# Reordered start-up of the seven-product FFN quads: activation rounds of pair 0, staging buffers and their counts, first weight loads, and form loads in the down phase

A Trainium2 kernel in raw Bass, reviewed for correctness before it was run.

## The reference

~~~python
import jax, jax.numpy as jnp
from jax import lax
import numpy as np
D_MODEL = 2048
BATCH = 1
SEQ = 512
DEPTH = 1
DEC_BATCH = 8
DEC_SEQ = 8
PAST_LEN = 4096
PAGE_SIZE = 128
D_MIX = D_MODEL
HEAD_DIM = 128
A_WIDTH = D_MIX // 2
A_HEADS = A_WIDTH // HEAD_DIM
B_WIDTH = D_MIX - A_WIDTH
B_GROUPS = B_WIDTH // HEAD_DIM
CHUNK = 128
CONV_W = 3
D_FF = ((8 * D_MODEL) // 3 + 255) // 256 * 256
IN_COLS = 2 * A_WIDTH + 3 * B_WIDTH
EPS = 1e-6
kernel_name = "hybrid_chunk_sgu_shortconv_convffn_step"
def rmsnorm(x, g):
    xf = x.astype(jnp.float32)
    xf = xf * lax.rsqrt(jnp.mean(xf * xf, axis=-1, keepdims=True) + EPS)
    return (xf * g.astype(jnp.float32)).astype(x.dtype)
def group_rmsnorm(y, g, n_groups):
    shp = y.shape
    yf = y.astype(jnp.float32).reshape(shp[:-1] + (n_groups, shp[-1] // n_groups))
    yf = yf * lax.rsqrt(jnp.mean(yf * yf, axis=-1, keepdims=True) + EPS)
    return (yf.reshape(shp) * g.astype(jnp.float32)).astype(y.dtype)
def causal_dwconv(z, prev, w, b):
    T = z.shape[1]
    zc = jnp.concatenate([prev.astype(z.dtype), z], axis=1)
    out = b.astype(z.dtype) + sum(w[k].astype(z.dtype) * zc[:, k:k + T] for k in range(CONV_W))
    return out, zc[:, T:]
def chunk_sgu(v, w_s, b_s):
    Bn, T, _ = v.shape
    L = min(T, CHUNK)
    n = -(-T // CHUNK)
    pad = n * L - T
    vp = jnp.pad(v, ((0, 0), (0, pad), (0, 0)))
    vr = vp.reshape(Bn, n, L, A_HEADS, HEAD_DIM)
    mask = jnp.tril(jnp.ones((L, L), dtype=bool))
    ws = w_s[:, :L, :L]
    ws = jnp.where(mask[None], ws, jnp.zeros_like(ws)).astype(v.dtype)
    bias = b_s[:, :L].T.astype(v.dtype)[None, None, :, :, None]
    mixed = jnp.einsum('hij,bcjhd->bcihd', ws, vr) + bias
    return mixed.reshape(Bn, n * L, A_WIDTH)[:, :T]
def layer(x, mix_prev, ffn_prev, norm_mix_g, w_in, sgu_norm_g, w_s, b_s,
          conv_mix_w, conv_mix_b, out_norm_a_g, out_norm_b_g, w_out,
          norm_ffn_g, w_gate, w_up, conv_ffn_w, conv_ffn_b, w_down):
    h = rmsnorm(x, norm_mix_g)
    p = h @ w_in
    o1, o2, o3, o4 = A_WIDTH, 2 * A_WIDTH, 2 * A_WIDTH + B_WIDTH, 2 * A_WIDTH + 2 * B_WIDTH
    u = jax.nn.gelu(p[..., :o1])
    v = rmsnorm(jax.nn.gelu(p[..., o1:o2]), sgu_norm_g)
    bg, cg, xb = p[..., o2:o3], p[..., o3:o4], p[..., o4:]
    y_a = u * chunk_sgu(v, w_s, b_s)
    zc, new_mix = causal_dwconv(cg * xb, mix_prev, conv_mix_w, conv_mix_b)
    y_b = bg * zc
    y = jnp.concatenate([group_rmsnorm(y_a, out_norm_a_g, A_HEADS),
                         group_rmsnorm(y_b, out_norm_b_g, B_GROUPS)], axis=-1)
    x = x + y @ w_out
    h = rmsnorm(x, norm_ffn_g)
    gate, new_ffn = causal_dwconv(h @ w_gate, ffn_prev, conv_ffn_w, conv_ffn_b)
    x = x + (jax.nn.silu(gate) * (h @ w_up)) @ w_down
    return x, new_mix, new_ffn, v
def setup_inputs(seed: int = 0) -> dict:
    key = jax.random.key(seed)
    ks = jax.random.split(key, 24)
    f32 = jnp.float32
    nrm = lambda k, s, sc=1.0: (jax.random.normal(k, s, f32) * sc)
    gain = lambda k, s: 1.0 + 0.1 * jax.random.normal(k, s, f32)
    return {
        "x_prompt": nrm(ks[0], (BATCH, SEQ, D_MODEL)),
        "x_sample": nrm(ks[1], (DEC_BATCH, DEC_SEQ, D_MODEL)),
        "state_conv_mix": nrm(ks[2], (DEPTH, DEC_BATCH, CONV_W - 1, B_WIDTH)),
        "state_conv_ffn": nrm(ks[3], (DEPTH, DEC_BATCH, CONV_W - 1, D_FF)),
        "norm_mix_g": gain(ks[4], (DEPTH, D_MODEL)),
        "w_in": nrm(ks[5], (DEPTH, D_MODEL, IN_COLS), D_MODEL ** -0.5),
        "sgu_norm_g": gain(ks[6], (DEPTH, A_WIDTH)),
        "w_s": nrm(ks[7], (DEPTH, A_HEADS, CHUNK, CHUNK), CHUNK ** -0.5),
        "b_s": gain(ks[8], (DEPTH, A_HEADS, CHUNK)),
        "conv_mix_w": nrm(ks[9], (DEPTH, CONV_W, B_WIDTH), CONV_W ** -0.5),
        "conv_mix_b": nrm(ks[10], (DEPTH, B_WIDTH), 0.01),
        "out_norm_a_g": gain(ks[11], (DEPTH, A_WIDTH)),
        "out_norm_b_g": gain(ks[12], (DEPTH, B_WIDTH)),
        "w_out": nrm(ks[13], (DEPTH, D_MIX, D_MODEL), D_MIX ** -0.5),
        "norm_ffn_g": gain(ks[14], (DEPTH, D_MODEL)),
        "w_gate": nrm(ks[15], (DEPTH, D_MODEL, D_FF), D_MODEL ** -0.5),
        "w_up": nrm(ks[16], (DEPTH, D_MODEL, D_FF), D_MODEL ** -0.5),
        "conv_ffn_w": nrm(ks[17], (DEPTH, CONV_W, D_FF), CONV_W ** -0.5),
        "conv_ffn_b": nrm(ks[18], (DEPTH, D_FF), 0.01),
        "w_down": nrm(ks[19], (DEPTH, D_FF, D_MODEL), D_FF ** -0.5),
        "final_norm_g": gain(ks[20], (D_MODEL,)),
    }
def reference(x_prompt, x_sample, state_conv_mix, state_conv_ffn,
              norm_mix_g, w_in, sgu_norm_g, w_s, b_s, conv_mix_w, conv_mix_b,
              out_norm_a_g, out_norm_b_g, w_out, norm_ffn_g, w_gate, w_up,
              conv_ffn_w, conv_ffn_b, w_down, final_norm_g):
    xp, xs = x_prompt, x_sample
    mix_p, ffn_p, mix_s, ffn_s, v_s = [], [], [], [], []
    for l in range(DEPTH):
        params = (norm_mix_g[l], w_in[l], sgu_norm_g[l], w_s[l], b_s[l],
                  conv_mix_w[l], conv_mix_b[l], out_norm_a_g[l], out_norm_b_g[l], w_out[l],
                  norm_ffn_g[l], w_gate[l], w_up[l], conv_ffn_w[l], conv_ffn_b[l], w_down[l])
        zero_mix = jnp.zeros((xp.shape[0], CONV_W - 1, B_WIDTH), xp.dtype)
        zero_ffn = jnp.zeros((xp.shape[0], CONV_W - 1, D_FF), xp.dtype)
        xp, nm, nf, _ = layer(xp, zero_mix, zero_ffn, *params)
        mix_p.append(nm)
        ffn_p.append(nf)
        xs, nm, nf, vrows = layer(xs, state_conv_mix[l], state_conv_ffn[l], *params)
        mix_s.append(nm)
        ffn_s.append(nf)
        v_s.append(vrows)
    y_prompt = rmsnorm(xp, final_norm_g)
    y_sample = rmsnorm(xs, final_norm_g)
    new_conv_mix_prompt = jnp.stack(mix_p)
    new_conv_ffn_prompt = jnp.stack(ffn_p)
    new_conv_mix_sample = jnp.stack(mix_s)
    new_conv_ffn_sample = jnp.stack(ffn_s)
    new_chunk_v_sample = jnp.stack(v_s)
    return (y_prompt, y_sample, new_conv_mix_prompt, new_conv_ffn_prompt,
            new_conv_mix_sample, new_conv_ffn_sample, new_chunk_v_sample)
_drawn_inputs = setup_inputs
def setup_inputs(seed=0):
    import zlib
    import numpy as np
    out = dict(_drawn_inputs(seed))
    spreads = {}
    factors = {'conv_mix_b': 8.0, 'conv_ffn_b': 8.0}
    for name, (base, spread) in spreads.items():
        noise = np.random.default_rng([zlib.crc32(name.encode()), seed]).standard_normal(out[name].shape)
        drawn = base * np.exp(spread * noise) if base else spread * noise
        out[name] = __import__('jax').numpy.asarray(drawn.astype(out[name].dtype))
    for name, factor in factors.items():
        out[name] = (out[name] * factor).astype(out[name].dtype)
    return out
~~~

## The kernel before

This version passed the check below.

Parts that the change does not touch are left out, as marked.

~~~python
from contextlib import ExitStack
import concourse.bass as bass
from concourse import mybir
F32 = mybir.dt.float32
F32R = mybir.dt.float32r
ALU = mybir.AluOpType
ACT = mybir.ActivationFunctionType
ds = bass.ds
P = 128
def build_layer(nc, x_prompt, x_sample, state_conv_mix, state_conv_ffn, norm_mix_g, w_in, sgu_norm_g,
                w_s, b_s, conv_mix_w, conv_mix_b, out_norm_a_g, out_norm_b_g, w_out, norm_ffn_g,
                w_gate, w_up, conv_ffn_w, conv_ffn_b, w_down, final_norm_g,
                y_prompt, y_sample, new_mix_prompt, new_ffn_prompt, new_mix_sample, new_ffn_sample,
                new_chunk_v):
    _, SEQ, DM = x_prompt.shape
    NB, NS, _ = x_sample.shape
    FF = w_gate.shape[2]
    AW = sgu_norm_g.shape[1]
    assert w_s.shape[2] == P and AW % P == 0 and conv_mix_b.shape[1] == AW and DM == 2 * AW
    SAMP = NB * NS
    T = SEQ + SAMP
    HALF = T // 2
    KT = DM // P
    HEADS = AW // P
    TB = SEQ // P
    FT = FF // P
    PK = KT // 2
    PJ = KT // 2
    STD = 2
    PAIRS = FT // 2
    VISITS = KT // 2
    CHUNKS = ((0, 3), (3, 3), (6, 4), (10, 4), (14, 4), (18, 4))
    LAST_V = VISITS * (len(CHUNKS) - 1)
    X2_CHUNK = 2
    LATE_ROUNDS = {25: 1, 27: 2, 29: 3}
    JM = 4
    IN_TILES = w_in.shape[2] // P
    IN_PIECES = 2 * IN_TILES
    G0 = IN_PIECES + 2 * KT
    NQ = 7
    N0 = G0 + 4 * STD + NQ * (4 - STD)
    N_LAST = N0 + NQ * (FT - 5)
    D0 = N0 + NQ * (FT - 4)
    ZP = 2 + SEQ + NB * (2 + NS)
    CV = ZP - 2
    ROWS = 2 + 2 * NB
    EPS = 1e-6
    ctx = ExitStack()
    with ctx:
        def psum(name, shape):
            return ctx.enter_context(nc.psum_tensor(name, shape, F32))
        def sem(name):
            return ctx.enter_context(nc.semaphore(name))
        base = -(-nc.sbuf_base // 32) * 32
        ARENA = 212800
        ctx.enter_context(nc.sbuf_tensor("arena", [P, ARENA // 4], F32))
# ... lines 57 to 68 left out
        X = sb("X", [P, KT, T])
# ... lines 70 to 94 left out
        FORM = 2 * PJ * HALF * 4
# ... lines 96 to 144 left out
        SLOT = JM * 2 * HALF * 4
# ... lines 146 to 164 left out
        G_MIX, G_FFN, G_FIN, G_SGU, G_OUT, MIX_W, MIX_B = 0, 16, 32, 48, 56, 72, 96
        ps = psum("ps", [P, 8, 512])
        def pair(p, half):
            return ps[:, 2 * p + half, 0:HALF]
        def xq(js, e, half):
            return X[:, :, :].rearrange("p (j e) (h t) -> p j e h t", e=2, h=2)[:, js, e, half, :]
        def xqr(js, e, half):
            return Xr[:, :, :].rearrange("p (j e) (h t) -> p j e h t", e=2, h=2)[:, js, e, half, :]
        T_BANK, SSQ_BANK, MIX_BANK = 4, 5, 6
# ... lines 174 to 284 left out
        scratch = nc.dram_tensor("xT_scratch", [P, KT * T], F32).ap()
# ... lines 286 to 294 left out
        x2_scratch = nc.dram_tensor("x2_scratch", [P, KT * T], F32).ap()
        act_scratch = nc.dram_tensor("act_scratch", [P, NQ * PAIRS * T], F32).ap()
# ... lines 297 to 303 left out
            n = visit(v)[1]
            return down_s0[:, 0:n] if v == 0 else down_s[:, v % 2, 0:n]
        def down_form(v, k):
            n = visit(v)[1]
            e, odd = ((0, 0), None, (1, 0), (0, 0), (1, 0), (1, 1), (0, 1))[k] or (0, 0)
            return down_sum(v) if k == 1 else down_buf(v)[:, 0:n, e, odd, :]
        def quad_form(t):
            return (raw[:, 1], raw[:, 0], raw_e[:, :, :], raw_e[:, :, :], raw[:, 1], raw_d[:, :, :], raw[:, 0])[t]
        def act_stage(j, r):
            own = r == 2 and not (isinstance(j, int) and j in (0, PAIRS - 1))
            return (stage_b if own else stage)[:, 0:1 if r == 3 else 2], own
        def act_round(r):
            return ((ue[:, 0:2, :], slice(0, 2)), (ue[:, 0:5:4, :], slice(2, 5, 2)),
                    (ue[:, 1:3, :], slice(3, 7, 3)), (ue[:, 0:1, :], slice(5, 6)))[r]
        def first_piece(i, u):
            return i * (4 * NQ) + (N0 - 4 * NQ + NQ * u)
        def banks(v):
            if v < LAST_V:
                b = 4 * (v % 2)
# ... lines 323 to 327 left out
        def _(sp):
            def load(q, c, src, first=False):
                if not first:
                    sp.wait_ge(lo_ready, q - 1)
                dst = raw[:, c % 2]
                if len(src.shape) == 3 and src.shape[2] != P:
                    dst = dst.rearrange("p (k j) c -> p k (j c)", k=4)
                sp.dma_start(dst, src).then_inc(raw_landed[c % 2], 16)
            def col(w, n, half):
                return w[0][half * PK * P:(half + 1) * PK * P, ds(n * P, P)].rearrange("(k p) c -> p k c", p=P)
# ... lines 338 to 366 left out
                tile2(w_gate, f, G0 + 4 * f)
                tile2(w_up, f, G0 + 4 * f + 2)
            def quad_loads(i, u, first=False):
                n, f = first_piece(i, u), i * 4 + u
                def part(w, e, dst, landed):
                    sp.dma_start(dst, wpart(w, f, e)).then_inc(landed, 16)
                if first:
                    sp.wait_ge(lo_ready, n - 1)
                    part(w_gate, 0, raw[:, 0], raw_landed[0])
                    sp.wait_ge(b12_read, 1)
                    part(w_up, 0, raw_c[:, :, :], c_landed)
                    part(w_up, 1, raw_d[:, :, :], d_landed)
                    sp.wait_ge(lo_ready, n)
                    part(w_gate, 1, raw[:, 1], raw_landed[1])
                else:
                    sp.wait_ge(sum_done, i * 16 + (u * 4 - 4 * STD))
                    part(w_up, 0, raw_c[:, :, :], c_landed)
                    sp.wait_ge(lo_ready, n - 2)
                    part(w_gate, 1, raw[:, 1], raw_landed[1])
                    sp.wait_ge(lo_ready, n - 1)
                    part(w_up, 1, raw_d[:, :, :], d_landed)
                    sp.wait_ge(lo_ready, n)
                    part(w_gate, 0, raw[:, 0], raw_landed[0])
            quad_loads(0, 2, first=True)
            quad_loads(0, 3)
            with sp.Fori(1, FT // 4) as i:
                for u in range(4):
                    quad_loads(i, u)
            for v in range(VISITS * len(CHUNKS)):
                f0, n, g = visit(v)
                if v == 0:
                    sp.wait_ge(stage_b_out, 16 * (PAIRS - 2))
                    sp.wait_ge(sum_done, 4 * (FT - STD) - 1)
                elif v == 1:
                    sp.wait_ge(form_landed[1], 16)
                sp.wait_ge(lo_ready, N_LAST + 4 if v == 0 else D0 if v == 1 else D0 + NQ * (v - 1))
                sp.dma_start(down_buf(v)[:, 0:n].rearrange("p j e n c -> p (j e) (n c)"),
                             w_down[0][2 * f0 * P:2 * (f0 + n) * P, g * 2 * P:(g + 1) * 2 * P].rearrange(
                                 "(k p) c -> p k c", p=P)).then_inc(down_landed[v % 2], 16)
            for n in range(2):
                sp.wait_ge(out_a, n + 1)
# ... lines 408 to 417 left out
        def _(pool):
# ... lines 419 to 515 left out
            def store_act(j, r):
# ... lines 517 to 519 left out
                g.dma_start(act_forms[:, to, ds(j, 1), :].rearrange("p t a s -> p t (a s)"),
                            st.bitcast(F32).rearrange("p n s t -> p n (s t)")
                            ).then_inc(stage_b_out if own else act_stored, 16)
            def pads_ffn(f):
                conv_pads(f + HEADS, ffn_state(f))
# ... lines 525 to 557 left out
            quad_after_odd(FT - 2, PAIRS - 2)
            def load_form(k, *free):
                f0, n = CHUNKS[k // NQ]
                pool.wait_ge(*free)
# ... lines 562 to 568 left out
            def sums13(v):
                pool.wait_ge(down_landed[v % 2], 16 * (v // 2 + 1))
                if v == 1:
                    pool.wait_ge(piece_done, D0)
                    pool.wait_ge(s13_ready, 2)
                    pool.wait_ge(lo_ready, D0 + 3)
                g.tensor_tensor(down_sum(v), down_form(v, 6), down_form(v, 5), ALU.add).then_inc(s13_ready, 1)
                g.tensor_tensor(down_form(v, 6), down_form(v, 0), down_form(v, 6), ALU.subtract).then_inc(s13_ready, 1)
            def snap_add(v, n, ready, j, half):
                pool.wait_ge(ready, v + 1)
                xt = X[:, j, half * HALF:(half + 1) * HALF]
                g.tensor_tensor(xt, xt, snaps[:, n, :], ALU.add).then_inc(snap_added, 1)
            def fin_sum(j):
                pool.wait_ge(fsq_ready, j + 1)
                pool.wait_ge(facc_done, j + 1)
                g.tensor_tensor(facc[:, :], facc[:, :], fin_sq[j % 2][:, :], ALU.add).then_inc(facc_done, 1)
            pool.wait_ge(act_stored, 16 * 10)
            pool.wait_ge(stage_b_out, 16 * 2)
            for k, n in ((0, 1), (1, 1), (2, 2), (3, 2), (4, 3), (5, 4), (6, 3)):
                if k == 4:
                    pool.wait_ge(down_landed[0], 16)
                load_form(k, piece_done, N_LAST + n)
            store_act(PAIRS - 1, 0)
            rows_ffn(FT - 1)
            for v in range(VISITS * len(CHUNKS)):
                ch, gv = v // VISITS, v % VISITS
                if ch == X2_CHUNK + 1:
# ... lines 596 to 612 left out
                if v == 5:
                    pool.wait_ge(rows_out, 5 * 16)
                    g.memset(facc[:, :], 0.0).then_inc(facc_done, 1)
                if v >= VISITS:
                    snap_add(v, 2, u2_snap, 2 * gv, 1)
                if v > LAST_V:
                    fin_sum(2 * gv - 1)
                if 0 <= v - 1 - X2_CHUNK * VISITS < VISITS:
                    add_x2((v - 1) % VISITS, v - 1)
                if v == 1:
                    for k in (7, 8):
                        load_form(k, piece_done, N_LAST + 5)
                elif 3 <= v <= 5:
                    load_form(v + 6, lo_ready, D0 + 2 * NQ)
                if v in LATE_ROUNDS:
                    store_act(PAIRS - 1, LATE_ROUNDS[v])
                if 1 <= ch < len(CHUNKS) - 1 and gv < 5:
                    if ch == len(CHUNKS) - 2 and gv == 0:
                        pool.wait_ge(act_stored, 16 * (3 * PAIRS + 2))
                    k = NQ * (ch + 1) + gv
                    load_form(k, piece_done, D0 + NQ * (VISITS * ch - 1) + (k - 12) % NQ + 1)
                if ch < len(CHUNKS) - 1 and gv == VISITS - 1:
                    for t in (5, 6):
                        if t == 6:
                            pool.wait_ge(down_landed[(v + 2) % 2], 16 * ((v + 2) // 2 + 1))
                        load_form(NQ * (ch + 1) + t, piece_done, D0 + NQ * v + t - 4)
            fin_sum(KT - 2)
            for n in range(2):
                pool.wait_ge(out_d, n + 1)
                cols = slice(n * AW, (n + 1) * AW)
                g.dma_start(y_prompt[0][0:P, cols], out_nat[:, 0, cols]).then_inc(stored, 16)
            pool.wait_ge(out_d, 3)
            g.dma_start(y_sample.rearrange("b s d -> (b s) d"), out_nat[0:SAMP, TB, :]).then_inc(stored, 16)
            pool.wait_ge(out_d, 4)
            g.dma_start(y_prompt[0][2 * P:3 * P, :], out_nat[:, 2, :]).then_inc(stored, 16)
        @block.scalar
        def _(act):
            a = nc.scalar
            def split_hi(q, c, free=None):
                if free is not None:
                    act.wait_ge(*free)
                act.wait_ge(raw_landed[c % 2], landed(q, c))
                a.activation(w_hi[:, c % 4], raw[:, c % 2], ACT.Copy).then_inc(hi_ready, 1)
            def down_hi(m):
                v, k = m // NQ, m % NQ
                act.wait_ge(piece_done, D0 + m - 3)
                if k == 0:
                    act.wait_ge(down_landed[v % 2], 16 * (v // 2 + 1))
                elif k == 1:
                    act.wait_ge(s13_ready, 2 * v + 1)
# ... lines 663 to 667 left out
            def landed(q, c):
                return (q - c % 2) * 8 + 16
            def root(n, scale, prev):
                act.wait_ge(ssq_done, n)
                if prev is not None:
                    act.wait_ge(*prev)
                a.activation(rms[:, 0:SEQ], ps[:, SSQ_BANK, :], ACT.Sqrt, bias=eps_t, scale=scale)
                a.activation(rms[:, SEQ:T], ssq_samp, ACT.Sqrt, bias=eps_t, scale=scale).then_inc(rms_ready, 1)
# ... lines 676 to 762 left out
            with act.Fori(1, HEADS // 2) as i:
                for s in range(2):
# ... lines 765 to 771 left out
                    split2_hi(i * 4 + (2 * HEADS + 4 + 2 * s), 2 * s, i * 4 + (2 * HEADS + 1 + 2 * s))
            def tap2(k, w, b, prev):
                act.wait_ge(z_ready, k + 1)
                act.wait_ge(pads_ready, k + 1)
                if prev is not None:
                    act.wait_ge(*prev)
                a.activation(cv[:, :], zpad[:, 2:ZP], ACT.Identity, bias=b, scale=w).then_inc(tap2_done, 1)
            def group_b(i, c, first=False, last=False):
# ... lines 780 to 848 left out
            def act_hi(j, r, first=False):
                if r == 0:
                    act.wait_ge(act_sub, j * 4 + 1)
                elif r == 1:
                    act.wait_ge(act_prod, j * 2 + 2)
                else:
                    act.wait_ge(act_sub, j * 4 + (r + 1))
                st, own = act_stage(j, r)
                if own:
                    if not first:
                        act.wait_ge(stage_b_out, j * 16 - 16)
                elif isinstance(j, int) and j == 0:
                    if not first:
                        act.wait_ge(act_stored, 16 * r)
                else:
                    last = isinstance(j, int) and j == PAIRS - 1
                    act.wait_ge(act_stored, j * 48 + 16 * (r + 1 - (r == 3 and not last)))
                a.activation(st[:, :, 0, :], act_round(r)[0], ACT.Copy).then_inc(acthi_ready, 1)
            def a_landed(i, u):
                return i * 64 + (u * 16 + 16 * (G0 // 2 + 2 * STD + 1) - 16 * STD)
            def cd_landed(i, u):
                return i * 64 + (u * 16 + 16 - 16 * STD)
            def sums(i, u, k):
                return i * 16 + (u * 4 + k - 4 * STD)
            def form_hi(i, u, t):
                n = first_piece(i, u) + t
                c = (N0 + NQ * u + t) % 4
                act.wait_ge(piece_done, n - 3)
                if t < 2:
                    act.wait_ge(raw_landed[1 - t], a_landed(i, u))
                elif t == 5:
                    act.wait_ge(d_landed, cd_landed(i, u))
                else:
                    act.wait_ge(sum_done, sums(i, u, {2: 1, 3: 2, 4: 3, 6: 4}[t]))
                a.activation(w_hi[:, c], quad_form(t), ACT.Copy).then_inc(hi_ready, 1)
            def t_form_hi(dst, x, subs):
                for h in range(2):
                    js = slice(4 * h, 4 * h + 4)
                    act.wait_ge(t_sub, subs - 1 + h)
                    a.activation(dst(js), x(js), ACT.Copy).then_inc(t_hi, 1)
            def std_z(q):
                b = 4 * (q % 2)
# ... lines 891 to 901 left out
            act_hi(0, 0, first=True)
            t_form_hi(lambda js: tq[:, 1, 0, js], lambda js: xq(js, 0, 0), 4)
            form_hi(0, 2, 0)
            act.wait_ge(piece_done, G0 + 6)
            act.wait_ge(rows_saved, HEADS + 1)
            act.wait_ge(conv_done, HEADS + 1)
            std_z(1)
            tap2_ffn(1)
            form_hi(0, 2, 1)
            silu(1)
            form_hi(0, 2, 2)
            act.wait_ge(t_lo, 4)
            t_form_hi(lambda js: xqr(js, 0, 0), lambda js: xq(js, 1, 0), 6)
            act_hi(0, 1)
            def quad(i, u, prev=True, last=False):
                q = i * 4 + u
                j = i * 2 + (-1, 0, 0, 1)[u]
                n = first_piece(i, u)
                b = 4 * (u % 2)
                nxt = (i, u + 1) if u < 3 else (i + 1, 0)
                form_hi(i, u, 3)
                if prev:
                    silu(q - 1)
                else:
                    t_form_hi(lambda js: xqr(js, 1, 1), lambda js: xq(js, 0, 1), 8)
                act.wait_ge(piece_done, n + 2)
                act.wait_ge(z_ready, q + HEADS)
                a.activation(snap[:, :], ps[:, b, 0:HALF], ACT.Copy).then_inc(s1_done, 1)
                form_hi(i, u, 4)
                if prev and u % 2 == 0:
                    act_hi(j, 1)
                act.wait_ge(piece_done, n + 3)
                if u % 2 == 0:
                    act.wait_ge(act_ready, j * 4 + 2)
                act.wait_ge(act_prod, q)
                a.activation(up_sum[:, HALF:T], ps[:, b + 1, 0:HALF], ACT.Copy).then_inc(s5_done, 1)
                form_hi(i, u, 5)
                form_hi(i, u, 6)
                act_hi(j, 0 if u % 2 else 2, first=isinstance(j, int) and j == 1)
                act.wait_ge(piece_done, n + 4)
                act.wait_ge(c11_done, q - (STD - 1))
                a.activation(snap[:, :], ps[:, b, 0:HALF], ACT.Copy).then_inc(s2_done, 1)
                tap2_ffn(q)
                if last:
                    down_hi(0)
                    down_hi(1)
                else:
                    form_hi(*nxt, 0)
                    form_hi(*nxt, 1)
                act.wait_ge(piece_done, n + 6)
                a.activation(up_sum[:, 0:HALF], ps[:, b + 3, 0:HALF], ACT.Copy).then_inc(s4_done, 1)
                if last:
                    down_hi(2)
                else:
                    form_hi(*nxt, 2)
                if u % 2 == 0:
                    act_hi(j, 3)
            quad(0, 2, prev=False)
            quad(0, 3)
            for u in range(4):
                quad(1, u)
            with act.Fori(2, FT // 4 - 1) as i:
                for u in range(4):
                    quad(i, u)
            for u in range(4):
                quad(FT // 4 - 1, u, last=u == 3)
            down_hi(3)
            silu(FT - 1)
            def rows_stage():
                act.wait_ge(rows_t, 1)
                a.activation(ffn_stage[:, 0:4, :].rearrange("p n c -> p (n c)"), ps[:, 4, :], ACT.Copy)
# ... lines 973 to 995 left out
                act.wait_ge(piece_done, D0 + NQ * v + 6)
                a.activation(X[:, 2 * (v % VISITS) + 1, 0:HALF], ps[:, banks(v)[3], 0:HALF], ACT.Copy, scale=-1.0
                             ).then_inc(d_read, 1)
            def last_tile(j, read):
                act.wait_ge(bank_read, read)
                if j >= 2:
                    act.wait_ge(facc_done, j)
                else:
                    act.wait_ge(facc_done, 1)
                    act.wait_ge(act_stored, 16 * (3 * PAIRS + 2))
                a.activation(fin_sq[j % 2][:, :], X[:, j, :], ACT.Square).then_inc(fsq_ready, 1)
                if j >= 2:
                    act.wait_ge(f_t, j - 1)
                a.activation(fin_g[j % 2][:, :], X[:, j, :], ACT.Copy, scale=vecs[:, G_FIN + j:G_FIN + j + 1]).then_inc(fg_ready, 1)
            for v in range(VISITS * len(CHUNKS)):
                gv, m = v % VISITS, NQ * v
                bank_a, bank_b = banks(v)[0:2]
                if v >= 1:
                    down_hi(m + 3)
# ... lines 1015 to 1017 left out
                if v >= VISITS:
                    fill_d(v)
                down_hi(m + 4)
                bank_snap(v, 1, 1, bank_b, p5_snap)
                if v > LAST_V:
                    last_tile(2 * gv - 1, 3 * v)
                down_hi(m + 5)
                down_hi(m + 6)
                bank_snap(v, 2, 3, bank_a, u2_snap)
                if v == 2:
                    rows_stage()
                if v in LATE_ROUNDS:
                    act_hi(PAIRS - 1, LATE_ROUNDS[v])
                more = v + 1 < VISITS * len(CHUNKS)
                if more:
                    down_hi(m + 7)
                    down_hi(m + 8)
                if more:
                    down_hi(m + 9)
                take_d(v)
                if v >= LAST_V:
                    last_tile(2 * gv, 3 * v + 2)
            last_tile(KT - 1, 3 * VISITS * len(CHUNKS))
            act.wait_ge(fssq_done, 1)
            a.activation(rms_nat[:, 0:TB], ps[:, 0, 0:TB], ACT.Sqrt, bias=eps_t, scale=1.0 / DM)
            a.activation(rms_nat[0:SAMP, TB:TB + 1], ps[0:SAMP, 0, TB:TB + 1], ACT.Sqrt, bias=eps_t[0:SAMP],
                         scale=1.0 / DM).then_inc(frms_ready, 1)
# ... lines 1045 to 1050 left out
        def _(dve):
# ... lines 1052 to 1054 left out
            def split_lo(q, c):
                dve.wait_ge(hi_ready, q + 1)
                v.tensor_tensor(w_lo[:, c % 4], raw[:, c % 2], w_hi[:, c % 4].bitcast(F32),
                                ALU.subtract).then_inc(lo_ready, 1)
            def split2_lo(q, c):
                for s in range(2):
# ... lines 1061 to 1313 left out
            def gate_conv(f):
                conv_taps(f + HEADS, ffnv[:, 1, ds(f, 1)], ffnv[:, 0, ds(f, 1)])
            def act_lo(j, r):
                st = act_stage(j, r)[0]
                dve.wait_ge(acthi_ready, j * 4 + (r + 1))
                v.tensor_tensor(st[:, :, 1, :], act_round(r)[0], st[:, :, 0, :].bitcast(F32),
                                ALU.subtract).then_inc(act_ready, 1)
            def act_t1(j):
                dve.wait_ge(act_prod, j * 2 + 1)
                v.tensor_tensor(ue[:, 1, :], ue[:, 2, :], ue[:, 0, :], ALU.subtract).then_inc(act_sub, 1)
            def act_t32(j):
                dve.wait_ge(act_prod, j * 2 + 2)
                v.tensor_tensor(ue[:, 2, :], ue[:, 4, :], ue[:, 2, :], ALU.subtract).then_inc(act_sub, 1)
                v.tensor_tensor(ue[:, 1, :], ue[:, 4, :], ue[:, 1, :], ALU.subtract).then_inc(act_sub, 1)
            def act_t4(j):
                dve.wait_ge(act_sub, j * 4 + 3)
                dve.wait_ge(act_ready, j * 4 + 2)
                v.tensor_tensor(ue[:, 0, :], ue[:, 1, :], ue[:, 0, :], ALU.subtract).then_inc(act_sub, 1)
            def t_form(dst, in0, in1, done):
                for h in range(2):
                    js = slice(4 * h, 4 * h + 4)
                    if done is t_lo:
                        dve.wait_ge(t_hi, t_count[0] + 1)
                        t_count[0] += 1
                    v.tensor_tensor(dst(js), in0(js), in1(js), ALU.subtract).then_inc(done, 1)
            t_count = [0]
            def form_lo(i, u, t):
                n = first_piece(i, u) + t
                c = (N0 + NQ * u + t) % 4
                dve.wait_ge(hi_ready, n + 1)
                v.tensor_tensor(w_lo[:, c], quad_form(t), w_hi[:, c].bitcast(F32), ALU.subtract).then_inc(lo_ready, 1)
            def cd_landed(i, u):
                return i * 64 + (u * 16 + 16 - 16 * STD)
            def sums(i, u, k):
                return i * 16 + (u * 4 + k - 4 * STD)
            def sum1(i, u):
                dve.wait_ge(c_landed, cd_landed(i, u))
                dve.wait_ge(d_landed, cd_landed(i, u))
                dve.wait_ge(lo_ready, first_piece(i, u))
                v.tensor_tensor(raw_e[:, :, :], raw_c[:, :, :], raw_d[:, :, :], ALU.add).then_inc(sum_done, 1)
            def sum2(i, u):
                dve.wait_ge(lo_ready, first_piece(i, u) + 3)
                v.tensor_tensor(raw_e[:, :, :], raw_e[:, :, :], raw[:, 0], ALU.subtract).then_inc(sum_done, 1)
            def sum3(i, u):
                dve.wait_ge(sum_done, sums(i, u, 3))
                v.tensor_tensor(raw[:, 0], raw[:, 0], raw_c[:, :, :], ALU.subtract).then_inc(sum_done, 1)
            def sum4(i, u):
                dve.wait_ge(sum_done, sums(i, u, 2))
                v.tensor_tensor(raw[:, 1], raw[:, 1], raw_e[:, :, :], ALU.subtract).then_inc(sum_done, 1)
            def std_times(q):
                b = 4 * (q % 2)
# ... lines 1365 to 1383 left out
            t_form(lambda js: xq(js, 0, 1), lambda js: xq(js, 1, 1), lambda js: xq(js, 0, 1), t_sub)
            t_form(lambda js: tq[:, 1, 1, js], lambda js: xq(js, 0, 0), lambda js: tq[:, 1, 0, js].bitcast(F32), t_lo)
            form_lo(0, 2, 0)
            sum1(0, 2)
            gate_conv(1)
            form_lo(0, 2, 1)
            form_lo(0, 2, 2)
            dve.wait_ge(act_ready, 1)
            std_times(1)
            act_t32(0)
            sum2(0, 2)
            act_lo(0, 1)
            act_t4(0)
            def up2(q, n, b):
                dve.wait_ge(piece_done, n)
                dve.wait_ge(s5_done, q - (STD - 1))
                v.tensor_tensor(up_sum[:, HALF:T], ps[:, b, 0:HALF], up_sum[:, HALF:T], ALU.add)
            def c21(q, b):
                dve.wait_ge(s4_done, q - (STD - 1))
                v.tensor_tensor(up_sum[:, 0:HALF], ps[:, b, 0:HALF], up_sum[:, 0:HALF], ALU.subtract).then_inc(quad_read, 1)
            def times_gate(q, j, odd):
                dve.wait_ge(act_ready, j * 4 + odd)
                to = ue[:, 4 if odd else 2, :]
                dve.wait_ge(quad_read, q - (STD - 1))
                dve.wait_ge(silu_done, q + 1)
                v.tensor_tensor(ue[:, 0, :], up_sum[:, 0:HALF], cv[:, 0:HALF], ALU.mult)
# ... lines 1410 to 1412 left out
            def quad(i, u, prev=True, last=False):
                q = i * 4 + u
                n = first_piece(i, u)
                b = 4 * (u % 2)
                nxt = (i, u + 1) if u < 3 else (i + 1, 0)
                j = i * 2 + (-1, 0, 0, 1)[u]
                if prev:
                    up2(q - 1, n, 4 - b)
                    c21(q - 1, 4 - b)
                form_lo(i, u, 3)
                if not prev:
                    sum4(i, u)
                sum3(i, u)
                if prev:
                    times_gate(q - 1, j, 1 - u % 2)
                    if u % 2:
                        act_t1(j)
                    else:
                        act_t32(j)
                else:
                    t_form(lambda js: xqr(js, 1, 0), lambda js: xq(js, 1, 0), lambda js: xqr(js, 0, 0).bitcast(F32), t_lo)
                form_lo(i, u, 4)
                if prev and u % 2 == 0:
                    act_lo(j, 1)
                    act_t4(j)
                form_lo(i, u, 5)
                dve.wait_ge(piece_done, n + 2)
                dve.wait_ge(s1_done, q - (STD - 1))
                v.tensor_tensor(zpad[:, 2:2 + HALF], ps[:, b + 2, 0:HALF], snap[:, :], ALU.add).then_inc(c11_done, 1)
                if not prev:
                    t_form(lambda js: xqr(js, 0, 1), lambda js: xq(js, 0, 1), lambda js: xqr(js, 1, 1).bitcast(F32), t_lo)
                form_lo(i, u, 6)
                act_lo(j, 0 if u % 2 else 2)
                dve.wait_ge(piece_done, n + 5)
                dve.wait_ge(s2_done, q - (STD - 1))
                dve.wait_ge(rows_saved, q + HEADS)
                m = SEQ - HALF
                v.tensor_tensor(zpad[:, 2 + HALF:2 + SEQ], ps[:, b + 1, 0:m], snap[:, 0:m], ALU.add)
                v.tensor_tensor(zs[:, :, 2:], samp8(ps[:, b + 1, m:HALF]), samp8(snap[:, m:HALF]),
                                ALU.add).then_inc(z_ready, 1)
                gate_conv(q)
                if last:
                    dve.wait_ge(down_landed[0], 16)
                    v.tensor_tensor(down_sum(0), down_form(0, 6), down_form(0, 5), ALU.add).then_inc(s13_ready, 1)
                    down_lo(0)
                    v.tensor_tensor(down_form(0, 6), down_form(0, 0), down_form(0, 6), ALU.subtract).then_inc(s13_ready, 1)
                    down_lo(1)
                    down_s2(0)
                    down_lo(2)
                    down_s4(0)
                else:
                    form_lo(*nxt, 0)
                    sum1(*nxt)
                    form_lo(*nxt, 1)
                    form_lo(*nxt, 2)
                    sum2(*nxt)
                    sum4(*nxt)
                if u % 2 == 0:
                    act_lo(j, 3)
            def down_lo(m):
                n = visit(m // NQ)[1]
                dve.wait_ge(hi_ready, D0 + m + 1)
                v.tensor_tensor(dw_lo[:, m % 4, 0:n], down_form(m // NQ, m % NQ), dw_hi[:, m % 4, 0:n].bitcast(F32),
                                ALU.subtract).then_inc(lo_ready, 1)
            def down_s2(vi):
                dve.wait_ge(s13_ready, 2 * vi + 2)
# ... lines 1479 to 1518 left out
            NV = VISITS * len(CHUNKS)
# ... lines 1520 to 1561 left out
        def _(pe):
# ... lines 1563 to 1569 left out
            def gemm(q, c, p, q1=None, mid=None, q3=None, y=False, half_done=None):
                for half in range(2):
                    cols = slice(half * HALF, (half + 1) * HALF)
                    for s in range(2):
                        if half == 0:
                            pe.wait_ge(lo_ready, q + s + 1)
                        for k in range(PK):
                            kk = s * PK + k
# ... lines 1578 to 1586 left out
            def gemm2_by_k(q, ready, after):
                for kk in range(KT):
                    s, k = kk // PK, kk % PK
                    pe.wait_ge(ready, kk + 1)
                    for tile in range(2):
                        c = 2 * tile + s
                        if k == 0:
                            pe.wait_ge(lo_ready, q + c + 1)
                        if kk == 0 and tile == 1:
                            pe.wait_ge(tile_read, IN_TILES)
# ... lines 1597 to 1649 left out
            for half in range(2):
                cols = slice(half * HALF, (half + 1) * HALF)
                pe.wait_ge(xlo_ready, 4 * 3 if half == 0 else 4 * (TB + 1))
                for tile in range(2):
                    if half == 0 and tile == 1:
                        pe.wait_ge(vec_ready, 3)
                    for s in range(2):
                        c = 2 * tile + s
                        if half == 0:
                            pe.wait_ge(lo_ready, c + 1)
                        for k in range(PK):
                            kk = s * PK + k
# ... lines 1662 to 1762 left out
            def first_quad():
                for half in range(2):
                    for s in range(2):
                        for k in range(PK):
# ... lines 1767 to 1769 left out
                            for tile in range(2):
                                c = tile + 2 * s
                                if half == 0 and k == 0:
                                    pe.wait_ge(lo_ready, G0 + c + 1)
                                last = three(ps[:, 2 * tile + half, 0:HALF], w_hi[:, c, k, :], w_lo[:, c, k, :],
                                             hq[:, 2 * half + e, 0, j, :], hq[:, 2 * half + e, 1, j, :], kk == 0, kk == KT - 1)
                                if half == 1 and k == PK - 1:
                                    last.then_inc(piece_done, 1)
            def std_quad(q):
# ... lines 1779 to 1782 left out
                for tile, half in ((0, 1), (1, 1), (0, 0), (1, 0)) if q == STD - 1 else ((0, 0), (0, 1), (1, 0), (1, 1)):
                    for s in range(2):
                        c = 2 * tile + s
                        if half == halves[0]:
                            pe.wait_ge(lo_ready, G0 + 4 * q + c + 1)
                        for k in range(PK):
                            kk = s * PK + k
# ... lines 1790 to 1798 left out
            for q in range(1, STD):
                std_quad(q)
            def b_form(t, part, j):
                if t in (0, 1, 4):
                    return hq[:, {0: 1, 1: 0, 4: 3}[t], part, j, :]
# ... lines 1804 to 1808 left out
            def product(i, u, t, bank, start, stop):
                n = first_piece(i, u) + t
                c = (N0 + NQ * u + t) % 4
                pe.wait_ge(lo_ready, n + 1)
                for j in range(PJ):
                    out = ps[:, bank, 0:HALF]
# ... lines 1815 to 1819 left out
            def quad(i, u, first=False):
# ... lines 1821 to 1824 left out
                else:
                    pe.wait_ge(quad_read, q - (STD + 1))
                product(i, u, 0, b + 2, True, True)
                product(i, u, 1, b, True, False)
# ... lines 1829 to 1831 left out
                if first and q == STD:
                    pe.wait_ge(t_lo, 4)
                pe.wait_ge(s1_done, q - (STD - 1))
                product(i, u, 3, b, False, False)
                pe.wait_ge(s5_done, q - (STD - 1))
                product(i, u, 4, b + 1, False, True)
                if first and q == STD:
                    pe.wait_ge(t_lo, 6)
                product(i, u, 5, b + 3, True, True)
                if first and q == STD:
                    pe.wait_ge(t_lo, 8)
                pe.wait_ge(s2_done, q - (STD - 1))
                product(i, u, 6, b, False, True)
            quad(0, 2, first=True)
# ... lines 1846 to 1859 left out
            def down_product(vi, k, bank, start, stop):
                m = NQ * vi + k
                n = visit(vi)[1]
                form = NQ * (vi // VISITS) + k
                pe.wait_ge(lo_ready, D0 + m + 1)
                if vi % VISITS == 0:
                    pe.wait_ge(form_landed[form % 12], 16 * (form // 12 + 1))
# ... lines 1867 to 1923 left out
_INS = ["x_prompt", "x_sample", "state_conv_mix", "state_conv_ffn", "norm_mix_g", "w_in", "sgu_norm_g", "w_s",
        "b_s", "conv_mix_w", "conv_mix_b", "out_norm_a_g", "out_norm_b_g", "w_out", "norm_ffn_g", "w_gate",
        "w_up", "conv_ffn_w", "conv_ffn_b", "w_down", "final_norm_g"]
_OUTS = [(1, 512, 2048), (8, 8, 2048), (1, 1, 2, 1024), (1, 1, 2, 5632), (1, 8, 2, 1024), (1, 8, 2, 5632),
         (1, 8, 8, 1024)]
def kernel(**inputs):
# ... lines 1930 to 1935 left out
    for name in _INS:
        a = _np.ascontiguousarray(inputs[name])
        arrays[f"in_{name}_dram"] = a
        args.append(nc.dram_tensor(f"in_{name}_dram", a.shape, _mybir.dt.from_np(a.dtype), kind="ExternalInput").ap())
    for i, shape in enumerate(_OUTS):
        args.append(nc.dram_tensor(f"out_{i}_dram", shape, F32, kind="ExternalOutput").ap())
# ... lines 1942 to 1945 left out
~~~

## The change

The change shortens the hand-over from the two standard FFN tiles to the seven-product quads. In the first quad it takes pair 0's later activation rounds off the Vector engine's early path, gives round 2 of pair 0 the second staging buffer as in the other pairs, and loads both gate blocks before the buffers that wait for `b12_read`. `sum4` and the operand forms move to where the tensor engine needs them. The store counts are adjusted to match, and some form loads and the row staging in the down phase are spread out.

~~~diff
--- before.py
+++ after.py
@@ -309,9 +309,9 @@
             return down_sum(v) if k == 1 else down_buf(v)[:, 0:n, e, odd, :]
         def quad_form(t):
             return (raw[:, 1], raw[:, 0], raw_e[:, :, :], raw_e[:, :, :], raw[:, 1], raw_d[:, :, :], raw[:, 0])[t]
         def act_stage(j, r):
-            own = r == 2 and not (isinstance(j, int) and j in (0, PAIRS - 1))
+            own = r == 2 and not (isinstance(j, int) and j == PAIRS - 1)
             return (stage_b if own else stage)[:, 0:1 if r == 3 else 2], own
         def act_round(r):
             return ((ue[:, 0:2, :], slice(0, 2)), (ue[:, 0:5:4, :], slice(2, 5, 2)),
                     (ue[:, 1:3, :], slice(3, 7, 3)), (ue[:, 0:1, :], slice(5, 6)))[r]
@@ -372,13 +372,13 @@
                     sp.dma_start(dst, wpart(w, f, e)).then_inc(landed, 16)
                 if first:
                     sp.wait_ge(lo_ready, n - 1)
                     part(w_gate, 0, raw[:, 0], raw_landed[0])
+                    sp.wait_ge(lo_ready, n)
+                    part(w_gate, 1, raw[:, 1], raw_landed[1])
                     sp.wait_ge(b12_read, 1)
                     part(w_up, 0, raw_c[:, :, :], c_landed)
                     part(w_up, 1, raw_d[:, :, :], d_landed)
-                    sp.wait_ge(lo_ready, n)
-                    part(w_gate, 1, raw[:, 1], raw_landed[1])
                 else:
                     sp.wait_ge(sum_done, i * 16 + (u * 4 - 4 * STD))
                     part(w_up, 0, raw_c[:, :, :], c_landed)
                     sp.wait_ge(lo_ready, n - 2)
@@ -394,9 +394,9 @@
                     quad_loads(i, u)
             for v in range(VISITS * len(CHUNKS)):
                 f0, n, g = visit(v)
                 if v == 0:
-                    sp.wait_ge(stage_b_out, 16 * (PAIRS - 2))
+                    sp.wait_ge(stage_b_out, 16 * (PAIRS - 1))
                     sp.wait_ge(sum_done, 4 * (FT - STD) - 1)
                 elif v == 1:
                     sp.wait_ge(form_landed[1], 16)
                 sp.wait_ge(lo_ready, N_LAST + 4 if v == 0 else D0 if v == 1 else D0 + NQ * (v - 1))
@@ -581,10 +581,10 @@
             def fin_sum(j):
                 pool.wait_ge(fsq_ready, j + 1)
                 pool.wait_ge(facc_done, j + 1)
                 g.tensor_tensor(facc[:, :], facc[:, :], fin_sq[j % 2][:, :], ALU.add).then_inc(facc_done, 1)
-            pool.wait_ge(act_stored, 16 * 10)
-            pool.wait_ge(stage_b_out, 16 * 2)
+            pool.wait_ge(act_stored, 16 * 9)
+            pool.wait_ge(stage_b_out, 16 * 3)
             for k, n in ((0, 1), (1, 1), (2, 2), (3, 2), (4, 3), (5, 4), (6, 3)):
                 if k == 4:
                     pool.wait_ge(down_landed[0], 16)
                 load_form(k, piece_done, N_LAST + n)
@@ -618,24 +618,22 @@
                 if v > LAST_V:
                     fin_sum(2 * gv - 1)
                 if 0 <= v - 1 - X2_CHUNK * VISITS < VISITS:
                     add_x2((v - 1) % VISITS, v - 1)
-                if v == 1:
-                    for k in (7, 8):
-                        load_form(k, piece_done, N_LAST + 5)
+                if v in (1, 2):
+                    load_form(v + 6, piece_done, N_LAST + 5)
                 elif 3 <= v <= 5:
                     load_form(v + 6, lo_ready, D0 + 2 * NQ)
                 if v in LATE_ROUNDS:
                     store_act(PAIRS - 1, LATE_ROUNDS[v])
                 if 1 <= ch < len(CHUNKS) - 1 and gv < 5:
                     if ch == len(CHUNKS) - 2 and gv == 0:
-                        pool.wait_ge(act_stored, 16 * (3 * PAIRS + 2))
+                        pool.wait_ge(act_stored, 16 * (3 * PAIRS + 1))
                     k = NQ * (ch + 1) + gv
                     load_form(k, piece_done, D0 + NQ * (VISITS * ch - 1) + (k - 12) % NQ + 1)
                 if ch < len(CHUNKS) - 1 and gv == VISITS - 1:
+                    pool.wait_ge(down_landed[v % 2], 16 * (v // 2 + 2))
                     for t in (5, 6):
-                        if t == 6:
-                            pool.wait_ge(down_landed[(v + 2) % 2], 16 * ((v + 2) // 2 + 1))
                         load_form(NQ * (ch + 1) + t, piece_done, D0 + NQ * v + t - 4)
             fin_sum(KT - 2)
             for n in range(2):
                 pool.wait_ge(out_d, n + 1)
@@ -855,15 +853,12 @@
                     act.wait_ge(act_sub, j * 4 + (r + 1))
                 st, own = act_stage(j, r)
                 if own:
                     if not first:
-                        act.wait_ge(stage_b_out, j * 16 - 16)
-                elif isinstance(j, int) and j == 0:
-                    if not first:
-                        act.wait_ge(act_stored, 16 * r)
-                else:
+                        act.wait_ge(stage_b_out, j * 16)
+                elif not first:
                     last = isinstance(j, int) and j == PAIRS - 1
-                    act.wait_ge(act_stored, j * 48 + 16 * (r + 1 - (r == 3 and not last)))
+                    act.wait_ge(act_stored, j * 48 + 16 * (r - (r == 3 and not last)))
                 a.activation(st[:, :, 0, :], act_round(r)[0], ACT.Copy).then_inc(acthi_ready, 1)
             def a_landed(i, u):
                 return i * 64 + (u * 16 + 16 * (G0 // 2 + 2 * STD + 1) - 16 * STD)
             def cd_landed(i, u):
@@ -907,10 +902,10 @@
             act.wait_ge(conv_done, HEADS + 1)
             std_z(1)
             tap2_ffn(1)
             form_hi(0, 2, 1)
+            form_hi(0, 2, 2)
             silu(1)
-            form_hi(0, 2, 2)
             act.wait_ge(t_lo, 4)
             t_form_hi(lambda js: xqr(js, 0, 0), lambda js: xq(js, 1, 0), 6)
             act_hi(0, 1)
             def quad(i, u, prev=True, last=False):
@@ -921,14 +916,14 @@
                 nxt = (i, u + 1) if u < 3 else (i + 1, 0)
                 form_hi(i, u, 3)
                 if prev:
                     silu(q - 1)
-                else:
-                    t_form_hi(lambda js: xqr(js, 1, 1), lambda js: xq(js, 0, 1), 8)
                 act.wait_ge(piece_done, n + 2)
                 act.wait_ge(z_ready, q + HEADS)
                 a.activation(snap[:, :], ps[:, b, 0:HALF], ACT.Copy).then_inc(s1_done, 1)
                 form_hi(i, u, 4)
+                if not prev:
+                    t_form_hi(lambda js: xqr(js, 1, 1), lambda js: xq(js, 0, 1), 8)
                 if prev and u % 2 == 0:
                     act_hi(j, 1)
                 act.wait_ge(piece_done, n + 3)
                 if u % 2 == 0:
@@ -936,9 +931,10 @@
                 act.wait_ge(act_prod, q)
                 a.activation(up_sum[:, HALF:T], ps[:, b + 1, 0:HALF], ACT.Copy).then_inc(s5_done, 1)
                 form_hi(i, u, 5)
                 form_hi(i, u, 6)
-                act_hi(j, 0 if u % 2 else 2, first=isinstance(j, int) and j == 1)
+                if prev:
+                    act_hi(j, 0 if u % 2 else 2)
                 act.wait_ge(piece_done, n + 4)
                 act.wait_ge(c11_done, q - (STD - 1))
                 a.activation(snap[:, :], ps[:, b, 0:HALF], ACT.Copy).then_inc(s2_done, 1)
                 tap2_ffn(q)
@@ -953,8 +949,10 @@
                 if last:
                     down_hi(2)
                 else:
                     form_hi(*nxt, 2)
+                if not prev:
+                    act_hi(j, 2, first=True)
                 if u % 2 == 0:
                     act_hi(j, 3)
             quad(0, 2, prev=False)
             quad(0, 3)
@@ -1001,9 +999,9 @@
                 if j >= 2:
                     act.wait_ge(facc_done, j)
                 else:
                     act.wait_ge(facc_done, 1)
-                    act.wait_ge(act_stored, 16 * (3 * PAIRS + 2))
+                    act.wait_ge(act_stored, 16 * (3 * PAIRS + 1))
                 a.activation(fin_sq[j % 2][:, :], X[:, j, :], ACT.Square).then_inc(fsq_ready, 1)
                 if j >= 2:
                     act.wait_ge(f_t, j - 1)
                 a.activation(fin_g[j % 2][:, :], X[:, j, :], ACT.Copy, scale=vecs[:, G_FIN + j:G_FIN + j + 1]).then_inc(fg_ready, 1)
@@ -1023,17 +1021,16 @@
                     last_tile(2 * gv - 1, 3 * v)
                 down_hi(m + 5)
                 down_hi(m + 6)
                 bank_snap(v, 2, 3, bank_a, u2_snap)
-                if v == 2:
-                    rows_stage()
                 if v in LATE_ROUNDS:
                     act_hi(PAIRS - 1, LATE_ROUNDS[v])
                 more = v + 1 < VISITS * len(CHUNKS)
                 if more:
                     down_hi(m + 7)
+                    if v == 2:
+                        rows_stage()
                     down_hi(m + 8)
-                if more:
                     down_hi(m + 9)
                 take_d(v)
                 if v >= LAST_V:
                     last_tile(2 * gv, 3 * v + 2)
@@ -1389,12 +1386,10 @@
             form_lo(0, 2, 1)
             form_lo(0, 2, 2)
             dve.wait_ge(act_ready, 1)
             std_times(1)
-            act_t32(0)
             sum2(0, 2)
-            act_lo(0, 1)
-            act_t4(0)
+            sum4(0, 2)
             def up2(q, n, b):
                 dve.wait_ge(piece_done, n)
                 dve.wait_ge(s5_done, q - (STD - 1))
                 v.tensor_tensor(up_sum[:, HALF:T], ps[:, b, 0:HALF], up_sum[:, HALF:T], ALU.add)
@@ -1420,19 +1415,21 @@
                     up2(q - 1, n, 4 - b)
                     c21(q - 1, 4 - b)
                 form_lo(i, u, 3)
                 if not prev:
+                    act_lo(j, 1)
+                elif isinstance(q, int) and q == STD + 1:
                     sum4(i, u)
                 sum3(i, u)
                 if prev:
                     times_gate(q - 1, j, 1 - u % 2)
                     if u % 2:
                         act_t1(j)
                     else:
                         act_t32(j)
-                else:
+                form_lo(i, u, 4)
+                if not prev:
                     t_form(lambda js: xqr(js, 1, 0), lambda js: xq(js, 1, 0), lambda js: xqr(js, 0, 0).bitcast(F32), t_lo)
-                form_lo(i, u, 4)
                 if prev and u % 2 == 0:
                     act_lo(j, 1)
                     act_t4(j)
                 form_lo(i, u, 5)
@@ -1441,9 +1438,10 @@
                 v.tensor_tensor(zpad[:, 2:2 + HALF], ps[:, b + 2, 0:HALF], snap[:, :], ALU.add).then_inc(c11_done, 1)
                 if not prev:
                     t_form(lambda js: xqr(js, 0, 1), lambda js: xq(js, 0, 1), lambda js: xqr(js, 1, 1).bitcast(F32), t_lo)
                 form_lo(i, u, 6)
-                act_lo(j, 0 if u % 2 else 2)
+                if prev:
+                    act_lo(j, 0 if u % 2 else 2)
                 dve.wait_ge(piece_done, n + 5)
                 dve.wait_ge(s2_done, q - (STD - 1))
                 dve.wait_ge(rows_saved, q + HEADS)
                 m = SEQ - HALF
@@ -1465,9 +1463,14 @@
                     sum1(*nxt)
                     form_lo(*nxt, 1)
                     form_lo(*nxt, 2)
                     sum2(*nxt)
-                    sum4(*nxt)
+                    if prev:
+                        sum4(*nxt)
+                if not prev:
+                    act_t32(j)
+                    act_lo(j, 2)
+                    act_t4(j)
                 if u % 2 == 0:
                     act_lo(j, 3)
             def down_lo(m):
                 n = visit(m // NQ)[1]
~~~

## The check

The check is the build for the chip, then a run in the instruction-level simulator with its race detector on. The run must end, and the outputs must be finite and agree with the reference within bounds. The ways it can end:

A. it passes
B. a data race: two accesses to the same memory (SBUF, PSUM or DRAM) that nothing orders, a PSUM bank conflict among them
C. a semaphore race: a wait that different increments can meet, or an increment or clear that is not ordered with a wait and can change what the wait sees
D. deadlock or hang: instructions wait on each other for ever, whether the build finds the cycle, the simulator stops, or the run times out
E. NaN or inf turns up in an output or on the way
F. wrong values: finite, but they differ from the reference by more than the check allows
G. a read of memory that was never written or still holds another tile's data, or an access out of bounds
H. the build refuses the kernel: no space, an operand or instruction that the hardware rules do not allow, or a check of the builder such as low-precision accumulation
I. the chip stops the program with an error

## The review, before the run

Sizes: FT=44, PAIRS=22, HALF=288, N0=134, D0=414, and `first_piece(0,2)`=120.

**Store counts: safe.**
- Only pair 21 now keeps round 2 in `stage`. `act_stored` therefore totals 21·3+4=67=`3*PAIRS+1`, and `stage_b_out` totals 21=`PAIRS-1`.
- Chunk 0 (pairs 0–2) needs 9 and 3, as written.
- `act_hi(j,0)` waits for 48j, `act_hi(0,1)` for 16 and `act_hi(0,3)` for 32. `act_hi(1,2)` waits for `stage_b_out` 16. The late rounds wait for 64, 65 and 66 stores. Each equals the number of earlier stores.

**Weight sums: safe.**
- The order stays sum1, sum2, sum4, sum3 in every quad. For (0,2), `sum4` is before the quad. For (0,3), the `q == STD + 1` branch supplies it, because `if prev: sum4(*nxt)` skips it.
- `form_hi` therefore still maps t=4 to 3 sums and t=6 to 4.
- `raw[:, 1]` is loaded after `lo_ready` 120, when its last split has been read.

**Deadlock: none found in the visible code.**
- `form_hi(0,2,2)` before `silu(1)` needs sum1, which DVE issues before `gate_conv(1)`.
- In quad (0,2), `act_lo(0,1)` needs only the earlier `act_hi(0,1)`.
- `act_hi(0,2)` needs `act_sub` 3 from `act_t32(0)`, which does not wait for that ACT instruction.
- PE's `t_lo` 6 and 8 are still reached before products 5 and 6.
- Pool's quad order is hidden. It would block if `pads_ffn(2)` sat behind `store_act(0,2)`. The visible tail suggests that pads are done one quad ahead.

**Down phase: safe.** The moved `down_landed` wait has the same value as before and does not depend on form 12. Form 8 is needed only at visit 8. `rows_stage` now also follows `down_hi(21)`, which needs piece_done D0+18 and the visit 3 load. Neither appears to depend on the rows.

**First use of `stage_b`: moderate doubt.** It moves from quad (1,0) to the end of quad (0,2). Its address is hidden, but most earlier work is already ordered before that point.

**Least trusted: `act_t32(0)` at the end of quad (0,2).**
- It reads `ue[:, 4, :]` twice, as the odd tile's second-half product.
- The rounds use `ue` slots 0, 1, 2 and 4, never 3. `up_sum` is exactly two slots wide.
- On even u only, ACT waits `act.wait_ge(act_ready, j * 4 + 2)` before it writes `up_sum[:, HALF:T]`. `act_prod >= q` already covers the readers of `up_sum` itself.
- The extra wait makes sense if `up_sum[:, HALF:T]` is `ue[:, 4, :]`, with slot 3 as the other half. Even u is exactly when slot 4 holds a live product. The declarations are omitted, so this is an inference, but it explains both oddities.

With that overlay, the old order was safe. `act_t32(0)` preceded `act_lo(0,1)` on DVE, so `act_ready` 2 implied that both subtractions had read slot 4. The generic quads keep that order.

For pair 0, `act_lo(0,1)` now comes right after `form_lo(0,2,3)`, so `act_ready` reaches 2 early. ACT then runs `a.activation(up_sum[:, HALF:T], ps[:, b + 1, 0:HALF], ACT.Copy)` for q=2.

DVE reaches `act_t32(0)` only after `form_lo(0,3,2)`, whose `hi_ready` comes from a later ACT instruction. It also passes `s2_done` 1, which ACT raises after the copy. So the overwrite always comes first, and it is ordered, so no race is reported.

`ue[2]` and `ue[1]` are then built from q=2's raw up-product. The error enters rounds 2 and 3 of pair 0, meaning stored forms 3, 6 and 5. These values are finite. They feed 256 of the 5632 down-projection features, with errors of order one per feature, far above rounding. `y_prompt` and `y_sample` would be off.

If `up_sum` has its own memory, the reorder is harmless.

Chances: A 22%, B 8%, C 1%, D 6%, E 1%, F 58%, G 3%, H 1%, I 0%.

Forecast: F

## The result

The version read memory that it had not written, or went out of bounds.

~~~text
RuntimeError: Attempt to read data for sbuf tensor ue_73 (id: 31) accessed memory that's potentially conflicting with
  - up_sum_76 (line 67, 
~~~

## The repair

A later version passed the same check. Against the failing version:

~~~diff
--- before.py
+++ after.py
@@ -1410,18 +1410,19 @@
                 n = first_piece(i, u)
                 b = 4 * (u % 2)
                 nxt = (i, u + 1) if u < 3 else (i + 1, 0)
                 j = i * 2 + (-1, 0, 0, 1)[u]
                 if prev:
                     up2(q - 1, n, 4 - b)
                     c21(q - 1, 4 - b)
                 form_lo(i, u, 3)
                 if not prev:
+                    act_t32(j)
                     act_lo(j, 1)
                 elif isinstance(q, int) and q == STD + 1:
                     sum4(i, u)
                 sum3(i, u)
                 if prev:
                     times_gate(q - 1, j, 1 - u % 2)
                     if u % 2:
                         act_t1(j)
                     else:
@@ -1461,19 +1462,18 @@
                 else:
                     form_lo(*nxt, 0)
                     sum1(*nxt)
                     form_lo(*nxt, 1)
                     form_lo(*nxt, 2)
                     sum2(*nxt)
                     if prev:
                         sum4(*nxt)
                 if not prev:
-                    act_t32(j)
                     act_lo(j, 2)
                     act_t4(j)
                 if u % 2 == 0:
                     act_lo(j, 3)
             def down_lo(m):
                 n = visit(m // NQ)[1]
                 dve.wait_ge(hi_ready, D0 + m + 1)
                 v.tensor_tensor(dw_lo[:, m % 4, 0:n], down_form(m // NQ, m % NQ), dw_hi[:, m % 4, 0:n].bitcast(F32),
                                 ALU.subtract).then_inc(lo_ready, 1)
~~~

## Which parts matter

Each of these was run through the same check:

- only the part of the repair at lines 1419 to 1419 (from `act_lo(j, 1)`) of the failing version: failed with a data race ("RaceCondition: Single-core race (core 0) / WRITE(ue_73) without proper synchronization with prior op READ(ue_73) which is Activation instruction #319, but this WRITE is only synchronized with Activation instructions through #318. / Prior Instruction I-2376 : ACT Activation wait:S[act_sub]>=3 out=[dt.float32r@stage_b_104_set:[[1152, 128], [576, 2], [1, 288]]] in=[dt.float32@ue_73_set+288:[[1440, 128], [1, 576]], 0, 1, 0] func=ActivationFunctionType.Copy  update:S[acthi_ready]++1")
- only the part of the repair at lines 1470 to 1470 (from `act_t32(j)`) of the failing version: deadlocked ("DeadlockException: Deadlock detected! / simulate(): machine quiescent with 7 timeline(s) still parked — deadlock: /   core 0 I-12606: parked on SemWait { wait: SyncWait { sync_type: semaphore, id: 144, ant_name: Some("s1_done"), wait_mode: sem_ge_imm, wait_value: Some(2), wait_reg: None }, receive_overhead_ns: 12 }")

## Why

**What the tool says.** A read of `ue` touched bytes that the simulator attributes to `up_sum`. The two tensors therefore share bytes. The message is cut off, so it names neither the reading instruction nor the offset.

**Which read it is.** The code and the repair point to `act_t32(0)` at the end of DVE's first quad, (0,2). Both of its subtractions read `ue[:, 4, :]`. The printed uses fit `up_sum` lying over slots 3 and 4, with its second half on slot 4:
- No printed round uses slot 3.
- On even u only, ACT waits `act.wait_ge(act_ready, j * 4 + 2)` before it writes `up_sum[:, HALF:T]`. That is when slot 4 holds a live odd-tile product.

**How the order broke.** `act_ready` reaching 2 marks the end of `act_lo(0, 1)`. Before the change, DVE ran `act_t32(0)`, then `sum2(0, 2)`, then `act_lo(0, 1)`. The count of 2 therefore also meant that both subtractions had read slot 4.

The change keeps the wait but moves `act_t32` behind the signal:
1. DVE runs `form_lo(0,2,3)` and then `act_lo(0, 1)`. `act_ready` is now 2.
2. ACT writes `up_sum[:, HALF:T]` for q=2, and only after that issues `form_hi(0,2,5)`.
3. DVE's `form_lo(0,2,5)` waits for that `hi_ready`, so every later DVE instruction follows the overwrite.
4. DVE reaches `act_t32(0)` after `form_lo(0,3,2)` and `sum2`, and reads `ue` bytes that `up_sum` now owns.

Everything is ordered, but in the wrong order. The tool therefore reported a conflicting read rather than a race.

**The repair.** It moves `act_t32(j)` to just before `act_lo(j, 1)`. The count of 2 again covers both reads of slot 4, so this is a cure and does not merely quiet the checker. Nothing in the diff is unrelated.

**The early call alone.** `act_t32(0)` then runs twice. The first call brings `act_sub` to 3, taking pair 0's one `act_t1` as already counted. That releases `act_hi(0,2)`, which reads slots 1 and 2 into `stage_b`. The second call writes those slots. DVE is synchronised with ACT only through the instruction before that read; by ACT's code order this is `form_hi(0,3,2)`. This matches the reported race against Activation #319, with #318 as the last one covered.

**The deletion alone.** No `act_t32(0)` remains.
- ACT, at the end of quad (0,2), waits in `act_hi(j, 2, first=True)` for `act_sub` 3.
- DVE, at the end of the same quad, waits in `act_lo(j, 2)` for that copy's `acthi_ready`.
- DVE's next `act_sub` increment, in `act_t4`, comes after that wait, so the two hold each other.
- The parked wait `s1_done` >= 2 fits q=3. ACT's copy for it lies in quad (0,3), behind its stuck `act_hi`.

So both halves are needed.

**Not settled.** The exact overlay offset is inferred. It is also unknown why the early-call run stopped on the race and not on a stale read of slot 4 by its second `act_t32`.

## On a chip

Very probably it would do harm. ACT's write to `up_sum` is ordered before `act_t32(0)`, so on a chip the subtractions would take q=2's copy of `ps[:, b + 1, 0:HALF]` instead of pair 0's product, and `y_prompt` and `y_sample` would be finite and wrong with no error. This rests on the code's wait order, the tool's word that `ue` and `up_sum` share bytes, and the inferred slot; not run on a chip.

## The review in hindsight

The review named the cause but chose another letter. It inferred that `up_sum[:, HALF:T]` lies on `ue[:, 4, :]`. It saw that `act_ready` 2 had covered `act_t32(0)` only through the old DVE order, and showed that the overwrite now always comes first.

The sentence "So the overwrite always comes first, and it is ordered, so no race is reported" was right. The step that went wrong is passing from it directly to wrong values. That treats the race detector as the only check on memory before the final comparison. The simulator can also refuse a read of bytes that still hold another tensor's data. `ue` and `up_sum` are separate names in the code, so under the overlay the review had inferred, the read of `ue[:, 4, :]` trips that rule before any output is compared. The review gave G 3%.

Its reading of the counts held up. `act_sub` 3 as the gate for `act_hi(0,2)` is what both partial runs turned on.

## What to carry to other kernels

When an instruction is moved past a semaphore increment, list every read that the increment used to cover through program order, not only the operands of the instruction that raises it. Here `act_ready` 2 protected the reads of `act_t32` only because `act_t32` stood earlier on the same engine. When two tensors overlay the same bytes, an ordered but too-late read can show up in the simulator as a conflicting read, not as a race. Treat such a fix as a move: here, adding the early call without removing the late one raced, and removing the late one alone deadlocked.
